# A change to a kernel

A Trainium2 kernel in Tile. Each change is traced through the code before it is run; then its result is given, and at the end why.

## The inputs

From the reference program:

~~~python
D_MODEL = 1024
BATCH = 1
SEQ = 256
DEPTH = 2
D_MIX = D_MODEL
D_RG = D_MIX // 2
RG_BLOCKS = 8
RG_BLOCK_W = D_RG // RG_BLOCKS
CONV_W = 4
RG_C = 8.0
GLA_HEADS = 4
GLA_VD = D_MIX - D_RG
GLA_KD = GLA_VD // 2
GLA_DK = GLA_KD // GLA_HEADS
GLA_DV = GLA_VD // GLA_HEADS
GLA_RANK = 16
GLA_TAU = 16.0
GLA_CHUNK = 64
D_IN = 2 * D_RG + 2 * GLA_KD + 2 * GLA_VD + GLA_RANK
D_FF = 2816
N_EXPERTS = 8
TOP_K = 2
N_DENSE = (DEPTH + 1) // 2
N_MOE = DEPTH // 2
EPS = 1e-6
kernel_name = "hybrid_rglru_gla_moe_adaln_trunk"
_drawn_inputs = setup_inputs
def setup_inputs(seed: int = 0) -> dict:
    key = jax.random.key(seed)
    ks = jax.random.split(key, 32)
    def nrm(k, shape, scale):
        return scale * jax.random.normal(k, shape, jnp.float32)
    a0 = jax.random.uniform(ks[13], (DEPTH, D_RG), jnp.float32, 0.9, 0.999)
    a_root = a0 ** (1.0 / RG_C)
    rg_lambda = jnp.log(a_root) - jnp.log1p(-a_root)
    return {
        "x": nrm(ks[0], (BATCH, SEQ, D_MODEL), 1.0),
        "c": nrm(ks[1], (BATCH, D_MODEL), 1.0),
        "ada_w": nrm(ks[2], (DEPTH, D_MODEL, 6 * D_MODEL), 0.5 * D_MODEL ** -0.5),
        "ada_b": nrm(ks[3], (DEPTH, 6 * D_MODEL), 0.01),
        "norm_mix_g": 1.0 + nrm(ks[4], (DEPTH, D_MODEL), 0.05),
        "norm_ffn_g": 1.0 + nrm(ks[5], (DEPTH, D_MODEL), 0.05),
        "w_in": nrm(ks[6], (DEPTH, D_MODEL, D_IN), D_MODEL ** -0.5),
        "rg_conv_w": nrm(ks[7], (DEPTH, CONV_W, D_RG), CONV_W ** -0.5),
        "rg_conv_b": nrm(ks[8], (DEPTH, D_RG), 0.01),
        "rg_wa": nrm(ks[9], (DEPTH, RG_BLOCKS, RG_BLOCK_W, RG_BLOCK_W), RG_BLOCK_W ** -0.5),
        "rg_ba": nrm(ks[10], (DEPTH, D_RG), 0.01),
        "rg_wx": nrm(ks[11], (DEPTH, RG_BLOCKS, RG_BLOCK_W, RG_BLOCK_W), RG_BLOCK_W ** -0.5),
        "rg_bx": nrm(ks[12], (DEPTH, D_RG), 0.01),
        "rg_lambda": rg_lambda,
        "gla_wg2": nrm(ks[14], (DEPTH, GLA_RANK, GLA_KD), GLA_RANK ** -0.5),
        "gla_bg": nrm(ks[15], (DEPTH, GLA_KD), 0.1),
        "gla_norm_g": 1.0 + nrm(ks[16], (DEPTH, GLA_DV), 0.05),
        "w_out": nrm(ks[17], (DEPTH, D_MIX, D_MODEL), D_MIX ** -0.5),
        "ffn_w1": nrm(ks[18], (N_DENSE, D_MODEL, D_FF), D_MODEL ** -0.5),
        "ffn_w3": nrm(ks[19], (N_DENSE, D_MODEL, D_FF), D_MODEL ** -0.5),
        "ffn_w2": nrm(ks[20], (N_DENSE, D_FF, D_MODEL), D_FF ** -0.5),
        "router_w": nrm(ks[21], (N_MOE, D_MODEL, N_EXPERTS), D_MODEL ** -0.5),
        "moe_w1": nrm(ks[22], (N_MOE, N_EXPERTS, D_MODEL, D_FF), D_MODEL ** -0.5),
        "moe_w3": nrm(ks[23], (N_MOE, N_EXPERTS, D_MODEL, D_FF), D_MODEL ** -0.5),
        "moe_w2": nrm(ks[24], (N_MOE, N_EXPERTS, D_FF, D_MODEL), D_FF ** -0.5),
        "final_g": 1.0 + nrm(ks[25], (D_MODEL,), 0.05),
    }
def setup_inputs(seed=0):
    import zlib
    import numpy as np
    out = dict(_drawn_inputs(seed))
    spreads = {}
    factors = {'rg_conv_b': 4.403, 'rg_ba': 64.0, 'rg_bx': 44.518, 'gla_bg': 3.915, 'gla_norm_g': 3.926}
    for name, (base, spread) in spreads.items():
        noise = np.random.default_rng([zlib.crc32(name.encode()), seed]).standard_normal(out[name].shape)
        drawn = base * np.exp(spread * noise) if base else spread * noise
        out[name] = __import__('jax').numpy.asarray(drawn.astype(out[name].dtype))
    for name, factor in factors.items():
        out[name] = (out[name] * factor).astype(out[name].dtype)
    return out
~~~

## The kernel

This version passes the check below. Parts that the changes do not touch are left out, as marked.

~~~python
from contextlib import ExitStack
import concourse.bass as bass
import concourse.tile as tile
from concourse import mybir
from concourse._compat import with_exitstack
from concourse.masks import make_identity
F32 = mybir.dt.float32
F32R = mybir.dt.float32r
BF16 = mybir.dt.bfloat16
I32 = mybir.dt.int32
AF = mybir.ActivationFunctionType
ALU = mybir.AluOpType
AX = mybir.AxisListType
PSUM = bass.MemoryType.PSUM
P = 128
H = 64
SEQ, D, DEPTH = 256, 1024, 2
NT = SEQ // P
KD = D // P
DFF = 2816
KF = DFF // P
NE = 8
EPS = 1e-6
TAU = 16.0
RAW_BUFS = 6
MORE = 4
AHEAD = 3
SPLIT_BUFS = 5
HOLD_N = {0: (1, 0, 0, 0, 3), "f": (0,), 1: (2, 0, 0, 0, 2)}
LATE_ADA = 0
X_AT = 0
AT_DENSE = 4
ON = ((False,), (False,), (True,), (True,), (True,), (True,), (False,), (False,), (False,), (True,))
FILLS = ((2, 1, 1, 1, 1, 1, 1, 1, 1, 2), (0, 0, 1, 3, 0, 0, 0, 0, 0, 0))
HOLD_E = (0, 1, 1, 1, 1)
WIDE = 3
Q = 32
TURNS = "000" + "110" * 18 + "10" * 6 + "111"
_COLS = {}
def _plan_cols():
    off = 0
    for name, n in (
        ("nmg", 16), ("nfg", 16), ("cT", 8), ("convw", 32), ("convb", 8), ("ba", 8),
        ("bx", 8), ("lam", 8), ("bg", 4), ("glag", 2), ("rw", 64), ("ab", 96),
    ):
        _COLS[name] = (off, n)
        off += n
    return off
NCOLS = _plan_cols()
# ... lines 50 to 71 left out
):
    nc = tc.nc
    pe, dve, act, pool = nc.tensor, nc.vector, nc.scalar, nc.gpsimd
    cst = ctx.enter_context(tc.tile_pool(name="cst", bufs=1))
    wk = ctx.enter_context(tc.tile_pool(name="wk", bufs=2))
    rawp = ctx.enter_context(tc.tile_pool(name="rawp", bufs=RAW_BUFS))
    splp = ctx.enter_context(tc.tile_pool(name="splp", bufs=SPLIT_BUFS))
    front = ctx.enter_context(ExitStack())
    pre = front.enter_context(tc.tile_pool(name="pre", bufs=1))
    psb = ctx.enter_context(tc.tile_pool(name="psb", bufs=2, space=PSUM))
    psm = ctx.enter_context(tc.tile_pool(name="psm", bufs=2, space=PSUM))
    banks = [front.enter_context(tc.tile_pool(name="psa", bufs=4, space=PSUM))]
    uid = [0]
    def nm(s):
        uid[0] += 1
        return f"{s}{uid[0]}"
    def pa():
        return banks[0].tile([P, 512], F32, tag="a", name=nm("pa"))
    def pb():
        return psb.tile([P, 512], F32, tag="b", name=nm("pb"))
    def pm():
        return psm.tile([P, 512], F32, tag="m", name=nm("pm"))
    def const(shape, dt, name, pl=cst):
        return pl.tile(shape, dt, tag=name, name=name)
    BANKS = (pm, pm, pa, pa)
    pools = [rawp]
    once = []
    last_load = []
    def slot():
        if once:
            pl = once.pop(0)
        else:
            pl = pools.pop(0)
            pools.append(pl)
        if callable(pl):
            return pl()
        return pl.tile([P, 2048], F32, tag="raw", name=nm("raw"))
    def load(ap):
        t = slot()
        last_load[:] = [nc.sync.dma_start(t[:], ap)]
        return t
    def split(src, n=1024):
        hi = splp.tile([P, 1024], F32R, tag="whi", name=nm("whi"))
        lo = splp.tile([P, 1024], F32R, tag="wlo", name=nm("wlo"))
        with ExitStack() as order:
            if holds:
                for i in holds.pop(0):
                    order.enter_context(tc.issue_after(i.ins))
            act.activation(hi[:, :n], src, AF.Copy)
            dve.tensor_tensor(lo[:, :n], src, hi[:, :n].bitcast(F32), op=ALU.subtract)
        return hi, lo
    holds = []
    def hold(*plan):
        holds[:] = [behind for n, *behind in plan for _ in range(n)]
    def mm3(ps, l_hi, l_lo, r_hi, r_lo, first, last):
        pe.matmul(ps, l_hi, r_hi, start=first, stop=False)
        pe.matmul(ps, l_hi, r_lo, start=False, stop=False)
        return pe.matmul(ps, l_lo, r_hi, start=False, stop=last)
# ... lines 130 to 132 left out
    def col(name, i, n=1):
        o = _COLS[name][0] + i
        return cv[:, o:o + n]
# ... lines 136 to 180 left out
    def transpose(o, i):
        return pe.transpose(o, i, ident[:i.shape[0], :i.shape[0]])
    gate_m = const([P, D], F32, "gate_m", pre)
    gate_f = const([P, D], F32, "gate_f")
# ... lines 185 to 188 left out
    def ada(layer, kind, on_dve=True, bank=pb):
        n = ("sh_m", "sc_m", "gt_m", "sh_f", "sc_f", "gt_f").index(kind)
        is_gate = kind[:2] == "gt"
        acc = pre.tile([P, D], F32, tag="acc", name=nm("acc"))
# ... lines 193 to 229 left out
        else:
# ... lines 231 to 237 left out
            row = wk.tile([P, 512], F32, tag="s", name=nm("row"))
# ... lines 239 to 243 left out
            m = cst.tile([P, KD], F32, tag=f"{kind}{layer}", name=f"{kind}{layer}")
# ... lines 245 to 255 left out
    def put(*slices):
        queue.extend([g, 4] for g in slices)
    def left():
        return sum(n for _, n in queue)
    def fill(n):
        while queue and queue[0][1] == 0:
            next(queue.pop(0)[0])
        for _ in range(n):
            todo = [q for q in queue if q[1] > 0]
            if not todo:
                break
            next(todo[0][0])
            todo[0][1] -= 1
    def rest():
        fill(left())
        fill(0)
    sums = {}
    def square(t, c):
        if c == 0:
            sums[t] = wk.tile([P, 2], F32, tag=f"ss{t}", name=nm("ss"))
        junk = wk.tile([P, 512], F32, tag="s", name=nm("junk"))
        act.activation(junk[:], xs[:, t, c * 512:(c + 1) * 512], AF.Square, accum_out=sums[t][:, c:c + 1])
    def rms(t):
        ss = sums[t]
        rs = wk.tile([P, 1], F32, tag=f"rs{t}", name=nm("rs"))
        dve.tensor_scalar(rs[:], ss[:, 0:1], ss[:, 1:2], D * EPS, op0=ALU.add, op1=ALU.add)
        pool.tensor_tensor(rs[:], rs[:], mhalf[:, 0:1], op=ALU.pow)
        return rs
    def norm(kind, layer, h_hi, h_lo, alone=False):
        turned = []
        def block(t, c):
# ... lines 287 to 290 left out
            dg = pre.tile([P, P], F32, tag=f"dg{t}", name=nm("dg"))
# ... lines 292 to 299 left out
        def modulate():
            a, b = mod["sc_" + kind, layer], mod["sh_" + kind, layer]
            marks = []
            for j in range(4):
                tv = turned[j][:].rearrange("p (k t) -> p k t", k=2)
                h = pre.tile([P, 2, SEQ], F32, tag="h32", name=nm("h32"), bufs=2)
# ... lines 306 to 316 left out
    def wide(tag):
        return pre.tile([P, KD, SEQ], F32R, tag=tag, name=nm(tag))
    def load_fill(ap, n):
        t = load(ap)
        fill(n)
        return t
    def stationary_pair(ps, unit, h_hi, h_lo):
        parts = [split(unit[:, 0:1024]), split(unit[:, 1024:2048])]
        pv = ps.rearrange("p (b t) -> p b t", b=2)
        for b in range(2):
            for k in range(KD):
                hi, lo = parts[k // 4]
                o = (k % 4) * 256 + b * P
                wh, wl = hi[:, o:o + P], lo[:, o:o + P]
                pe.matmul(pv[:, b, :], wh, h_hi[:, k, :], start=(k == 0), stop=False)
                pe.matmul(pv[:, b, :], wh, h_lo[:, k, :], start=False, stop=False)
                pe.matmul(pv[:, b, :], wl, h_hi[:, k, :], start=False, stop=(k == KD - 1))
        return pv
    def residual(units, l_hi, l_lo, gate, block, n_fill=0, keep=0):
        acc = [[pb(), pb()], [pa(), pa()]]
        n = 2 * len(units)
        def add(k0, parts, t, c):
            for i, (hi, lo) in enumerate(parts):
                k = k0 + i
                last = mm3(acc[t][c][:], l_hi[:, k, t * P:(t + 1) * P], l_lo[:, k, t * P:(t + 1) * P],
                           hi[:, c * 512:(c + 1) * 512], lo[:, c * 512:(c + 1) * 512], k == 0, k == n - 1)
            return last
        def parts_of(u):
            w = load(units[u])
            if left() > keep:
                fill(n_fill)
            return [split(w[:, i * 1024:(i + 1) * 1024]) for i in range(2)]
# ... lines 349 to 353 left out
        parts = parts_of(len(units) - 2) + parts_of(len(units) - 1)
        for t in range(NT):
            for c in range(2):
                last = add(n - 4, parts, t, c)
                s = slice(c * 512, (c + 1) * 512)
                y = pre.tile([P, 512], F32, tag="y", name=nm("y"), bufs=2)
# ... lines 360 to 363 left out
    def mixer(layer, fills, h_hi, h_lo, after_norm, next_block):
        with (tc.tile_pool(name=f"mix{layer}", bufs=1) as mp,
              tc.tile_pool(name=f"mid{layer}", bufs=1, side="right", reuse_waits="tile") as md):
            def mt(shape, name, dt=F32):
                return (mp if name in ("ee", "ur") else md).tile(shape, dt, tag=name, name=f"{name}{layer}")
# ... lines 369 to 402 left out
            def chunks(t):
                return t.rearrange("p b (c i) -> p (b c) i", i=64)
# ... lines 405 to 483 left out
            for h in range(2):
                dve.copy_predicated(st[:, h], cmask[:].unsqueeze(1).to_broadcast([P, 4, P]),
                                    sc[h][:].rearrange("p (n i) -> p n i", n=4))
            def natural(u0, dst, func):
                ps = [pa(), pa()]
                for i in range(2):
# ... lines 490 to 501 left out
            vg = cst.tile([P, NT, D], F32, tag="xn", name=nm("vg"))
# ... lines 503 to 572 left out
    def dense(layer, per_unit, h_hi, h_lo, next_block):
        fill(AT_DENSE)
        with tc.tile_pool(name="ffn", bufs=1) as fp:
            a_hi = fp.tile([P, KF, SEQ], F32R, tag="a_hi", name="a_hi")
            a_lo = fp.tile([P, KF, SEQ], F32R, tag="a_lo", name="a_lo")
            for u in range(11):
                p1, p3 = pa(), pa()
                stationary_pair(p1[:], load(f1[u]), h_hi, h_lo)
                s = wk.tile([P, 512], F32, tag="s", name=nm("s"))
# ... lines 582 to 592 left out
    def router_set():
        layer = DEPTH - 1
        A, B = mod["sc_f", layer], mod["sh_f", layer]
# ... lines 596 to 605 left out
    def router_block():
        rwa, lb = ready["rwa"], ready["lb"]
        l = const([P, NT, NE], F32, "l")
        xT = cst.tile([P, KD, SEQ], F32, tag="xn", name="xT")
# ... lines 610 to 634 left out
    def experts():
        A, B = mod["sc_f", DEPTH - 1], mod["sh_f", DEPTH - 1]
        l, rss = ready["l"], ready["rss"]
        front.close()
        banks[:] = [ctx.enter_context(tc.tile_pool(name=n, bufs=b, space=PSUM, reuse_waits="tile"))
                    for n, b in (("psi", 3), ("pso", 1))]
        ep = ctx.enter_context(tc.tile_pool(name="moe", bufs=1, reuse_waits="tile"))
        def et(shape, name, dt=F32, bufs=1):
            return ep.tile(shape, dt, tag=name, name=nm(name), bufs=bufs)
        more = ctx.enter_context(tc.tile_pool(name="more", bufs=MORE, side="right", reuse_waits="tile"))
        first = ctx.enter_context(ExitStack())
        ahead = first.enter_context(tc.tile_pool(name="ahead", bufs=AHEAD, side="right", reuse_waits="tile"))
        once.extend([ahead] * AHEAD + [more] * MORE + [rawp] * RAW_BUFS)
        once.append(lambda: cst.tile([P, 2048], F32, tag="xn", name=nm("raw")))
        once.append(lambda: et([P, 2048], "big"))
        pools[:] = [more] * MORE + [rawp] * RAW_BUFS
        t_hi, t_lo = et([P, NT, D], "t_hi", F32R), et([P, NT, D], "t_lo", F32R)
        tri8 = et([P, NE, NE], "tri8")
        pool.memset(tri8[:], 1.0)
        pool.affine_select(tri8[:], tri8[:], pattern=[[1, NE], [-1, NE]], compare_op=ALU.is_gt, fill=0.0,
                           base=0, channel_multiplier=0)
        gt_, eq_ = et([P, NT, NE, NE], "gt_"), et([P, NT, NE, NE], "eq_")
        le = l[:].unsqueeze(3).to_broadcast([P, NT, NE, NE])
        lj = l[:].unsqueeze(2).to_broadcast([P, NT, NE, NE])
        dve.tensor_tensor(eq_[:], lj, le, op=ALU.is_equal)
        dve.tensor_tensor(eq_[:], eq_[:], tri8[:].unsqueeze(1).to_broadcast([P, NT, NE, NE]), op=ALU.mult)
        dve.tensor_tensor(gt_[:], lj, le, op=ALU.is_gt)
        dve.tensor_tensor(gt_[:], gt_[:], eq_[:], op=ALU.add)
        rank = et([P, NT, NE], "rank")
        dve.tensor_reduce(rank[:], gt_[:], axis=AX.X, op=ALU.add)
        sel = et([P, NT, NE], "sel")
        dve.tensor_scalar(sel[:], rank[:], 2.0, None, op0=ALU.is_lt)
# ... lines 667 to 687 left out
        pe.matmul(pv[:, 1, :], tri[:], selb[:, 1, :], start=False, stop=True)
        pos = et([P, NT, NE], "pos")
        dve.scalar_tensor_tensor(pos[:], pv, 1.0, sel[:], op0=ALU.add, op1=ALU.mult)
        iota_i = et([P, 2, P], "h32", I32, bufs=2)[:, 0, :]
        pool.iota(iota_i, pattern=[[1, P]], base=1, channel_multiplier=0)
        iota = et([P, P], "iota")
        dve.tensor_copy(iota[:], iota_i)
        def turned(oh, dt):
            tp = pm()
            tv = tp[:, :SEQ].rearrange("p (t s) -> p t s", t=NT)
            for t in range(NT):
                transpose(tv[:, t, :], oh[:, t, :].bitcast(F32))
            o = et([P, NT, P], "oht", dt, bufs=4)
            act.activation(o[:], tv, AF.Copy)
            return o
        idx_i = et([P, NE], "idx_i", I32)
# ... lines 704 to 710 left out
        placed, ids = {}, {}
        def by_place(src, name):
            o = et([P, NE], name)
            m, eq = placed["m"], placed["eq"]
            dve.tensor_tensor(eq[:], m[:], src.unsqueeze(1).to_broadcast(sq), op=ALU.mult)
            dve.tensor_reduce(o[:], eq[:], axis=AX.X, op=ALU.add)
            return o
        def place(behind):
# ... lines 719 to 722 left out
            m, eq = (ep.tile(sq, F32, tag=n_, name=nm(n_)) for n_ in ("pm_", "pe_"))
# ... lines 724 to 737 left out
            return last
        def place_rest():
            for name, src in (("pos", pos), ("gates", gates)):
                placed[name] = [by_place(src[:, t, :], f"{name}_p{t}") for t in range(NT)]
            over_f = by_place(placed["cnt"][:], "over_f")
            dve.tensor_tensor(over_f[:], over_f[:], cap[:], op=ALU.is_gt)
            over = et([P, NE + 1], "over", I32)
            dve.tensor_copy(over[:, :NE], over_f[:])
            most = et([P, 1], "most")
            dve.tensor_reduce(most[:], over_f[:], axis=AX.X, op=ALU.max)
            dve.tensor_copy(over[:, NE:], most[:])
            past = et([P, NT, NE], "past")
            for t in range(NT):
                dve.tensor_tensor(past[:, t, :], placed["pos"][t][:], cap[:], op=ALU.subtract)
            placed.update(past=past, over=over)
        def of_place(w_, p, u):
            if p and p not in ids:
                with tc.issue_after(last_load[0].ins):
                    ids[p] = nc.values_load(placed["number"][0:1, p:p + 1], engines=(mybir.EngineType.SP,),
                                            min_val=0, max_val=NE - 1)
            return w_[0, u] if p == 0 else w_[bass.ds(ids[p], 1), u].rearrange("o p n -> (o p) n")
        def wide_place(p):
            return p < WIDE
        def slots(p):
            return P if wide_place(p) else H if p < NE - 1 else Q
        def gate_of(p, t):
            return (gates[:, t, 0:1] if p == 0 else placed["gates"][t][:, p:p + 1])
        xe = {}
        def prepare(places):
            oh = et([P, NT, 2, P], "oh", F32R)
            at = {}
            for i, p in enumerate(places):
                n = slots(p)
                lo_ = i * P + (0 if i else P - n)
                at[p] = lo_, lo_ + n
                for t in range(NT):
                    slot_of = pos[:, t, 0:1] if p == 0 else placed["pos"][t][:, p:p + 1]
                    if wide_place(p):
                        ohi = dve.tensor_scalar(oh[:, t, i, :], iota[:], slot_of, None, op0=ALU.is_equal)
                    else:
                        ohi = dve.tensor_scalar(oh[:, t, i, :].rearrange("p (i s) -> p i s", s=n),
                                                iota[:, :n].unsqueeze(1).to_broadcast([P, P // n, n]), slot_of, None,
# ... lines 780 to 801 left out
            for k in range(0, KD, 2):
                gp = pm()
                gv = gp[:, :2 * n].rearrange("p (k s) -> p k s", k=2)
                for kk in range(2):
                    for i, src in enumerate((t_hi, t_lo)):
                        for t in range(NT):
                            pe.matmul(gv[:, kk, :], src[:, t, (k + kk) * P:(k + kk + 1) * P],
                                      oh[:, t].rearrange("p i s -> p (i s)")[:, base:end],
                                      start=(i + t == 0), stop=(i + t == NT))
                for p in places:
                    r = slice(at[p][0] - base, at[p][1] - base)
                    x_hi, x_lo = xs_of[p]
                    dst = et([P, 2, P], "h32", bufs=2)[:] if wide_place(p) else x_hi[:, k:k + 2, :]
                    for kk in range(2):
                        ai = act.activation(dst[:, kk, :], gv[:, kk, r], AF.Identity,
                                            bias=B[:, k + kk:k + kk + 1], scale=A[:, k + kk:k + kk + 1])
                    if not wide_place(p):
                        continue
                    dve.tensor_copy(x_hi[:, k:k + 2, :], dst)
                    di = dve.tensor_tensor(x_lo[:, k:k + 2, :], dst, x_hi[:, k:k + 2, :].bitcast(F32),
                                           op=ALU.subtract)
                    marks.append((ai, di))
            if places[0] == 0:
                hold((HOLD_E[0],), (HOLD_E[1], expd, numbered), *((n_, *m) for n_, m in zip(HOLD_E[2:], marks)))
            for i, p in enumerate(places):
                xe[p] = (*xs_of[p], turned(oh[:, :, i, :], F32R))
        aa = {}
        def turn(p, c, a):
            n = 4 if c < 5 else 2
            tp = pm()
            tv = tp[:].rearrange("p (b s) -> p b s", b=4)
            for b in range(n):
                ti = transpose(tv[:, b, :], a[:, b * P:(b + 1) * P])
            o = slice(4 * c, 4 * c + n)
            if not aa:
                first.close()
                ap_ = ctx.enter_context(tc.tile_pool(name="inner", bufs=1, side="right", reuse_waits="tile"))
                aa["pool"] = ap_
            if c == 0 and wide_place(p):
                for h in ("a_hi", "a_lo"):
                    aa[h] = aa["pool"].tile([P, KF, P], F32R, tag=h, name=nm(h))
            if not wide_place(p):
                m = slots(p)
                if c == 0:
                    aa["a_n"] = et([P, KF, m], "big")
                g = wk.tile([P, 4, m], F32, tag="s", name=nm("g"))
                if m == H:
                    act.activation(g[:, :n, :], tv[:, :n, :H], AF.Silu)
                    dve.tensor_tensor(aa["a_n"][:, o, :], g[:, :n, :], tv[:, :n, H:], op=ALU.mult)
                    return
                both = wk.tile([P, 4, 2, m], F32, tag="s", name=nm("q"))
                tq = tv.rearrange("p b (i j s) -> p b i j s", i=2, j=2)
                act.activation(both[:, :n], tq[:, :n, :, 0, :], AF.Copy)
                dve.tensor_tensor(both[:, :n], both[:, :n], tq[:, :n, :, 1, :], op=ALU.add)
                ai = act.activation(g[:, :n, :], both[:, :n, 0, :], AF.Silu)
                di = dve.tensor_tensor(aa["a_n"][:, o, :], g[:, :n, :], both[:, :n, 1, :], op=ALU.mult)
                aa["late"] = ti, ai, di
                return
            a_hi, a_lo = aa["a_hi"], aa["a_lo"]
            aa["last"] = act.activation(a_hi[:, o, :], tv[:, :n, :], AF.Copy)
            dve.tensor_tensor(a_lo[:, o, :], tv[:, :n, :], a_hi[:, o, :].bitcast(F32), op=ALU.subtract)
        def inner_narrow(p, c):
            x_n = xe[p][0]
            m = slots(p)
            js = H // m
            ps = pa()
            n = 512 if c < 5 else 256
            nk = 4 if c < 5 else KD
            for h in range(KD // nk):
                w1, w3 = (load(of_place(w_, p, 2 * c + h)) for w_ in (m1, m3))
                for kk in range(nk):
                    k = nk * h + kk
                    for i, w in enumerate((w1, w3)):
                        r = H * i + m * (k % js)
                        pe.matmul(ps[r:r + m, :n], x_n[:, k, :], w[:, kk * n:(kk + 1) * n],
                                  start=(k < js), stop=(k >= KD - js))
            a = wk.tile([P, 512], F32, tag="s", name=nm("s"))
            act.activation(a[:, :n], ps[:, :n], AF.Copy)
            return a
        def inner(e, c):
            if not wide_place(e):
                return inner_narrow(e, c)
            x_hi, x_lo, _ = xe[e]
            p1, p3 = pa(), pa()
            if c < 5:
                n = 512
                for h in range(2):
                    for ps, w_ in ((p1, m1), (p3, m3)):
                        w = load(of_place(w_, e, 2 * c + h))
                        for j in range(2):
                            hi, lo = split(w[:, j * 1024:(j + 1) * 1024])
                            for kk in range(2):
                                k = 4 * h + 2 * j + kk
                                mm3(ps[:], x_hi[:, k, :], x_lo[:, k, :], hi[:, kk * 512:(kk + 1) * 512],
                                    lo[:, kk * 512:(kk + 1) * 512], k == 0, k == KD - 1)
            else:
                n = 256
                for ps, w_ in ((p1, m1), (p3, m3)):
                    w = load(of_place(w_, e, 10))
                    for j in range(2):
                        hi, lo = split(w[:, j * 1024:(j + 1) * 1024])
                        for kk in range(4):
                            k = 4 * j + kk
                            mm3(ps[:, :n], x_hi[:, k, :], x_lo[:, k, :], hi[:, kk * n:(kk + 1) * n],
                                lo[:, kk * n:(kk + 1) * n], k == 0, k == KD - 1)
            a = wk.tile([P, 512], F32, tag="s", name=nm("s"))
            act.activation(a[:, :n], p1[:, :n], AF.Silu)
            dve.tensor_tensor(a[:, :n], a[:, :n], p3[:, :n], op=ALU.mult)
            return a
        def outer(e, units, acc):
            if not wide_place(e):
                m = slots(e)
                js = H // m
                acc = acc or banks[1].tile([P, 512], F32, tag="o", name=nm("po"))
                for u in units:
                    w = load(of_place(m2, e, u))
                    for i in range(2):
                        k = 2 * u + i
                        for c in range(2):
                            r = H * c + m * (k % js)
                            pe.matmul(acc[r:r + m, :], aa["a_n"][:, k, :],
                                      w[:, i * 1024 + c * 512:i * 1024 + (c + 1) * 512],
                                      start=(k < js), stop=(k >= KF - js))
                return acc
            acc = acc or [pb(), pb()]
            def add(k, part, c):
                s = slice(c * 512, (c + 1) * 512)
                mm3(acc[c][:], aa["a_hi"][:, k, :], aa["a_lo"][:, k, :], part[0][:, s], part[1][:, s],
                    k == 0, k == KF - 1)
            for u in units:
                w = load(of_place(m2, e, u))
                parts = [split(w[:, i * 1024:(i + 1) * 1024]) for i in range(2)]
                if u < 10:
                    for i in range(2):
                        for c in range(2):
                            add(2 * u + i, parts[i], c)
                else:
                    for c in range(2):
                        for i in range(2):
                            add(2 * u + i, parts[i], c)
            return acc
        def scatter(e, acc):
            oht = xe[e][2]
            ob = cst.tile([P, NT, D], F32R, tag="xn", name=nm("ob"))
            def parts(i, src, gate):
                o_hi, o_lo = ob[:, i, 0:512], ob[:, i, 512:1024]
                o = wk.tile([P, 512], F32, tag="s", name=nm("o"))
                dve.tensor_tensor(o[:], src, gate, op=ALU.mult)
                act.activation(o_hi, o[:], AF.Copy)
                dve.tensor_tensor(o_lo, o[:], o_hi.bitcast(F32), op=ALU.subtract)
                return o_hi, o_lo
            def add(c, t, sp):
                s = slice(c * 512, (c + 1) * 512)
                dve.scalar_tensor_tensor(xs[:, t, s], sp[:], gate_of(e, t), xs[:, t, s], op0=ALU.mult, op1=ALU.add)
            if wide_place(e):
                for c in range(2):
                    o_hi, o_lo = parts(c, acc[c][:], gate_f[:, c * 512:(c + 1) * 512])
                    for t in range(NT):
                        sp = pm()
                        pe.matmul(sp[:], oht[:, t, :], o_hi, start=True, stop=False)
                        pe.matmul(sp[:], oht[:, t, :], o_lo, start=False, stop=True)
                        add(c, t, sp)
                return
            o_hi, o_lo = parts(0, acc[:], aa["gate_n"][:])
            for t in range(NT):
                sp = [b() for b in ((pa, pa) if t and e == NE - 1 else (pm, pm))]
                for i, o in enumerate((o_hi, o_lo)):
                    for c in range(2):
                        r = slice(H * c, H * c + H)
                        pe.matmul(sp[c][:], oht[r, t, :], o[r], start=(i == 0), stop=(i == 1))
                for c in range(2):
                    add(c, t, sp[c])
        def gate_halves(behind):
            gn = aa["gate_n"] = et([P, 512], "gate_n")
            with tc.issue_after(behind.ins):
                for i in range(2):
                    r = slice(H * i, H * i + H)
                    act.activation(gn[r], gate_f[r, i * 512:(i + 1) * 512], AF.Copy)
        def last_gain():
            fgt = aa["pool"].tile([P, NT, D], F32, tag="a_lo", name="fgt")
            act.dma_start(fgt[:, 0, :], fg.to_broadcast([P, D]))
            act.activation(fgt[:, 1, :], fgt[:, 0, :], AF.Copy, scale=32.0)
            aa["fgt"] = fgt[:, 1, :]
        def steps(p):
            for c in range(6):
                a = inner(p, c)
                def rest_of(c=c, a=a):
                    turn(p, c, a)
                    if p == 0 and c == 1:
                        place_rest()
                        gate_halves(aa["last"])
                        prepare((WIDE, WIDE + 1))
                    if c == 5 and wide_place(p) and p + 1 < WIDE:
                        prepare((p + 1,))
                    if c == 5 and not wide_place(p) and (p - WIDE) % 2 and p + 1 < NE:
                        prepare(tuple(range(p + 1, min(p + 3, NE))))
                yield rest_of
            acc = None
            for units in ((0, 1, 2, 3), (4, 5, 6, 7), (8, 9, 10)):
                acc = outer(p, units, acc)
                def rest_of(u=units[-1], acc=acc):
                    if u == 10:
                        scatter(p, acc)
                        if p == WIDE - 1:
                            last_gain()
                yield rest_of
        def all_steps(places):
            for p in places:
                yield from steps(p)
        prepare((0,))
        streams = [all_steps(range(WIDE)), all_steps(range(WIDE, NE))]
        left_over = None
        for i in map(int, TURNS):
            rest_of = next(streams[i])
            if left_over:
                left_over()
            left_over = rest_of
        left_over()
        fgt = aa["fgt"]
        fin = et([P, NT, D], "big")
        def last_norm():
            for t in range(NT):
                for c in range(2):
                    square(t, c)
                rs = rms(t)
                dve.scalar_tensor_tensor(fin[:, t, :], xs[:, t, :], rs[:], fgt, op0=ALU.mult, op1=ALU.mult)
                nc.sync.dma_start(out[t * P:(t + 1) * P, :], fin[:, t, :])
        last_norm()
        with ExitStack() as order:
            for i in (*aa["late"], last_load[0]):
                order.enter_context(tc.issue_after(i.ins))
            flag = nc.values_load(placed["over"][0:1, NE:NE + 1], min_val=0, max_val=1)
        with tc.If(flag > 0):
            for e in range(NE):
                mine = nc.values_load(placed["over"][0:1, e:e + 1], min_val=0, max_val=1)
                with tc.If(mine > 0):
                    oh = et([P, NT, P], "oh")
                    for t in range(NT):
                        dve.tensor_scalar(oh[:, t, :], iota[:], placed["past"][:, t, e:e + 1], None, op0=ALU.is_equal)
                    h = et([P, KD, P], "x_hi")
                    for q in range(2):
                        gp = pm()
                        gv = gp[:].rearrange("p (k s) -> p k s", k=4)
                        for kk in range(4):
                            k = 4 * q + kk
                            for i, src in enumerate((t_hi, t_lo)):
                                for t in range(NT):
                                    pe.matmul(gv[:, kk, :], src[:, t, k * P:(k + 1) * P].bitcast(F32), oh[:, t, :],
                                              start=(i + t == 0), stop=(i + t == NT))
                        for kk in range(4):
                            k = 4 * q + kk
                            act.activation(h[:, k, :], gv[:, kk, :], AF.Identity, bias=B[:, k:k + 1], scale=A[:, k:k + 1])
                    oht = turned(oh, F32)
                    aT = aa["pool"].tile([P, KF, P], F32, tag="a_hi", name=nm("aT"))
                    for c in range(6):
                        n = 512 if c < 5 else 256
                        nk = 4 if c < 5 else 8
                        p1, p3 = pa(), pa()
                        for hh in range(KD // nk):
                            for ps, w_ in ((p1, m1), (p3, m3)):
                                w = load(of_place(w_, e, 2 * c + hh))
                                for kk in range(nk):
                                    k = nk * hh + kk
                                    pe.matmul(ps[:, :n], h[:, k, :], w[:, kk * n:(kk + 1) * n],
                                              start=(k == 0), stop=(k == KD - 1))
                        a = wk.tile([P, 512], F32, tag="s", name=nm("s"))
                        act.activation(a[:, :n], p1[:, :n], AF.Silu)
                        dve.tensor_tensor(a[:, :n], a[:, :n], p3[:, :n], op=ALU.mult)
                        nb = n // P
                        tp = pm()
                        tv = tp[:].rearrange("p (b s) -> p b s", b=4)
                        for b in range(nb):
                            transpose(tv[:, b, :], a[:, b * P:(b + 1) * P])
                        act.activation(aT[:, 4 * c:4 * c + nb, :], tv[:, :nb, :], AF.Copy)
                    acc = [pb(), pb()]
                    for u in range(11):
                        w = load(of_place(m2, e, u))
                        for i in range(2):
                            k = 2 * u + i
                            for c in range(2):
                                pe.matmul(acc[c][:], aT[:, k, :], w[:, i * 1024 + c * 512:i * 1024 + (c + 1) * 512],
                                          start=(k == 0), stop=(k == KF - 1))
                    for c in range(2):
                        s = slice(c * 512, (c + 1) * 512)
                        o = wk.tile([P, 512], F32, tag="s", name=nm("oo"))
                        dve.tensor_tensor(o[:], acc[c][:], gate_f[:, s], op=ALU.mult)
                        for t in range(NT):
                            sp = pm()
                            pe.matmul(sp[:], oht[:, t, :], o[:], start=True, stop=True)
                            dve.scalar_tensor_tensor(xs[:, t, s], sp[:], gate_of(e, t), xs[:, t, s],
                                                     op0=ALU.mult, op1=ALU.add)
            last_norm()
    def fresh(kind, layer, alone=False):
        hs[kind, layer] = wide("wide_hi"), wide("wide_lo")
        return norm(kind, layer, *hs[kind, layer], alone)
# ... lines 1097 to 1116 left out
    def cols8(v):
        v = v.reshape(-1, P)
        return v.T
    def k_units(w, cols):
        w = w.reshape(KD, P, -1, 256)
        return w.transpose(2, 1, 0, 3).reshape(-1, P, 2048)
    def half_units(w):
        w = w.reshape(2, 4, P, -1, 512)
        return w.transpose(3, 0, 2, 1, 4).reshape(-1, P, 2048)
    def row_units(w):
        return w.reshape(-1, 2, P, 1024).transpose(0, 2, 1, 3).reshape(-1, P, 2048)
# ... lines 1128 to 1134 left out
    def win_units(w):
        return np.concatenate([
            k_units(w[:, 0:512], 512),
            k_units(w[:, 1280:1536], 256),
            k_units(w[:, 1024:1280], 256),
            half_units(w[:, 1536:2048]),
            k_units(w[:, 512:1024], 512),
            half_units(w[:, 2048:2560]),
        ])
    def moe_units(w):
        return np.concatenate([half_units(w[:, :2560]), k_units(w[:, 2560:], 256)])
# ... lines 1146 to 1164 left out
def kernel(**inputs):
# ... lines 1166 to 1173 left out
    for name, a in laid.items():
        arrays[f"in_{name}_dram"] = a
        args.append(nc.dram_tensor(f"in_{name}_dram", a.shape, _mybir.dt.from_np(a.dtype), kind="ExternalInput").ap())
    args.append(nc.dram_tensor("out_0_dram", (SEQ, D), F32, kind="ExternalOutput").ap())
# ... lines 1178 to 1182 left out
~~~

## The check

Each version is built for the chip and then run in the instruction-level simulator with its race detector on. The run must end, and the outputs must be finite and agree with the reference within bounds. A version can fail by a data race, a semaphore race, a deadlock, NaN or inf, wrong values, a read of memory that it has not written, or a refusal by the build. The simulator fills memory that was never written with NaN and refuses most reads of bytes that still belong to an earlier tile. Tile gives a tile its slot at its first write; tiles of one tag take their slots in the order in which the code first writes them, while other ready work may be reordered; a deadlock over slots is found when the kernel is built. The race detector takes semaphore waits and drains, with what follows from them, as order. Queue order serves between TensorE's matmuls and transposes, except in the row-tile case below; on another engine it does not order a compute instruction's write after an earlier compute instruction's read, whatever the distance. It also counts as data races, when nothing orders them, two engines on one PSUM bank and 32-partition quadrant, reads included; two matmuls from different row tiles of one tiling mode into one bank and quadrant; and two Pool instructions in which different Q7 cores both read or both write the same 16 partitions, the cores being counted from each operand's start partition. A wait on an engine's compute instruction covers its earlier compute instructions. Most reads of SBUF or PSUM bytes last written under another tensor's name are refused, padding included.

## Change 1, to the kernel above

~~~diff
--- before.py
+++ after.py
@@ -23,8 +23,7 @@
 EPS = 1e-6
 TAU = 16.0
 RAW_BUFS = 6
-MORE = 4
-AHEAD = 3
+MORE = 7
 SPLIT_BUFS = 5
 HOLD_N = {0: (1, 0, 0, 0, 3), "f": (0,), 1: (2, 0, 0, 0, 2)}
 LATE_ADA = 0
@@ -35,7 +34,7 @@
 HOLD_E = (0, 1, 1, 1, 1)
 WIDE = 3
 Q = 32
-TURNS = "000" + "110" * 18 + "10" * 6 + "111"
+TURNS = "00000" + "110" * 28 + "10" * 3 + "1"
 _COLS = {}
 def _plan_cols():
     off = 0
@@ -95,14 +94,10 @@
         return pl.tile(shape, dt, tag=name, name=name)
     BANKS = (pm, pm, pa, pa)
     pools = [rawp]
-    once = []
     last_load = []
     def slot():
-        if once:
-            pl = once.pop(0)
-        else:
-            pl = pools.pop(0)
-            pools.append(pl)
+        pl = pools.pop(0)
+        pools.append(pl)
         if callable(pl):
             return pl()
         return pl.tile([P, 2048], F32, tag="raw", name=nm("raw"))
@@ -642,18 +637,13 @@
         def et(shape, name, dt=F32, bufs=1):
             return ep.tile(shape, dt, tag=name, name=nm(name), bufs=bufs)
         more = ctx.enter_context(tc.tile_pool(name="more", bufs=MORE, side="right", reuse_waits="tile"))
-        first = ctx.enter_context(ExitStack())
-        ahead = first.enter_context(tc.tile_pool(name="ahead", bufs=AHEAD, side="right", reuse_waits="tile"))
-        once.extend([ahead] * AHEAD + [more] * MORE + [rawp] * RAW_BUFS)
-        once.append(lambda: cst.tile([P, 2048], F32, tag="xn", name=nm("raw")))
-        once.append(lambda: et([P, 2048], "big"))
-        pools[:] = [more] * MORE + [rawp] * RAW_BUFS
+        pools[:] = [more] * MORE + [rawp] * RAW_BUFS + [lambda: cst.tile([P, 2048], F32, tag="xn", name=nm("raw"))]
         t_hi, t_lo = et([P, NT, D], "t_hi", F32R), et([P, NT, D], "t_lo", F32R)
         tri8 = et([P, NE, NE], "tri8")
         pool.memset(tri8[:], 1.0)
         pool.affine_select(tri8[:], tri8[:], pattern=[[1, NE], [-1, NE]], compare_op=ALU.is_gt, fill=0.0,
                            base=0, channel_multiplier=0)
-        gt_, eq_ = et([P, NT, NE, NE], "gt_"), et([P, NT, NE, NE], "eq_")
+        gt_, eq_ = et([P, NT, NE, NE], "oht", bufs=4), et([P, NT, NE, NE], "oht", bufs=4)
         le = l[:].unsqueeze(3).to_broadcast([P, NT, NE, NE])
         lj = l[:].unsqueeze(2).to_broadcast([P, NT, NE, NE])
         dve.tensor_tensor(eq_[:], lj, le, op=ALU.is_equal)
@@ -688,7 +678,7 @@
         pe.matmul(pv[:, 1, :], tri[:], selb[:, 1, :], start=False, stop=True)
         pos = et([P, NT, NE], "pos")
         dve.scalar_tensor_tensor(pos[:], pv, 1.0, sel[:], op0=ALU.add, op1=ALU.mult)
-        iota_i = et([P, 2, P], "h32", I32, bufs=2)[:, 0, :]
+        iota_i = et([P, 2, P], "oht", I32, bufs=4)[:, 0, :]
         pool.iota(iota_i, pattern=[[1, P]], base=1, channel_multiplier=0)
         iota = et([P, P], "iota")
         dve.tensor_copy(iota[:], iota_i)
@@ -764,7 +754,7 @@
             return (gates[:, t, 0:1] if p == 0 else placed["gates"][t][:, p:p + 1])
         xe = {}
         def prepare(places):
-            oh = et([P, NT, 2, P], "oh", F32R)
+            oh = et([P, NT, 2, P], "ob", F32R)
             at = {}
             for i, p in enumerate(places):
                 n = slots(p)
@@ -811,7 +801,7 @@
                 for p in places:
                     r = slice(at[p][0] - base, at[p][1] - base)
                     x_hi, x_lo = xs_of[p]
-                    dst = et([P, 2, P], "h32", bufs=2)[:] if wide_place(p) else x_hi[:, k:k + 2, :]
+                    dst = wk.tile([P, 2, P], F32, tag="s", name=nm("h"))[:] if wide_place(p) else x_hi[:, k:k + 2, :]
                     for kk in range(2):
                         ai = act.activation(dst[:, kk, :], gv[:, kk, r], AF.Identity,
                                             bias=B[:, k + kk:k + kk + 1], scale=A[:, k + kk:k + kk + 1])
@@ -825,41 +815,32 @@
                 hold((HOLD_E[0],), (HOLD_E[1], expd, numbered), *((n_, *m) for n_, m in zip(HOLD_E[2:], marks)))
             for i, p in enumerate(places):
                 xe[p] = (*xs_of[p], turned(oh[:, :, i, :], F32R))
-        aa = {}
+        aa, inners = {}, {}
         def turn(p, c, a):
             n = 4 if c < 5 else 2
             tp = pm()
             tv = tp[:].rearrange("p (b s) -> p b s", b=4)
             for b in range(n):
                 ti = transpose(tv[:, b, :], a[:, b * P:(b + 1) * P])
-            o = slice(4 * c, 4 * c + n)
-            if not aa:
-                first.close()
-                ap_ = ctx.enter_context(tc.tile_pool(name="inner", bufs=1, side="right", reuse_waits="tile"))
-                aa["pool"] = ap_
-            if c == 0 and wide_place(p):
-                for h in ("a_hi", "a_lo"):
-                    aa[h] = aa["pool"].tile([P, KF, P], F32R, tag=h, name=nm(h))
             if not wide_place(p):
                 m = slots(p)
-                if c == 0:
-                    aa["a_n"] = et([P, KF, m], "big")
+                inners[p, c] = a_n = et([P, 4, m], "a_n", bufs=2)
                 g = wk.tile([P, 4, m], F32, tag="s", name=nm("g"))
                 if m == H:
                     act.activation(g[:, :n, :], tv[:, :n, :H], AF.Silu)
-                    dve.tensor_tensor(aa["a_n"][:, o, :], g[:, :n, :], tv[:, :n, H:], op=ALU.mult)
+                    dve.tensor_tensor(a_n[:, :n, :], g[:, :n, :], tv[:, :n, H:], op=ALU.mult)
                     return
                 both = wk.tile([P, 4, 2, m], F32, tag="s", name=nm("q"))
                 tq = tv.rearrange("p b (i j s) -> p b i j s", i=2, j=2)
                 act.activation(both[:, :n], tq[:, :n, :, 0, :], AF.Copy)
                 dve.tensor_tensor(both[:, :n], both[:, :n], tq[:, :n, :, 1, :], op=ALU.add)
                 ai = act.activation(g[:, :n, :], both[:, :n, 0, :], AF.Silu)
-                di = dve.tensor_tensor(aa["a_n"][:, o, :], g[:, :n, :], both[:, :n, 1, :], op=ALU.mult)
+                di = dve.tensor_tensor(a_n[:, :n, :], g[:, :n, :], both[:, :n, 1, :], op=ALU.mult)
                 aa["late"] = ti, ai, di
                 return
-            a_hi, a_lo = aa["a_hi"], aa["a_lo"]
-            aa["last"] = act.activation(a_hi[:, o, :], tv[:, :n, :], AF.Copy)
-            dve.tensor_tensor(a_lo[:, o, :], tv[:, :n, :], a_hi[:, o, :].bitcast(F32), op=ALU.subtract)
+            inners[p, c] = a_hi, a_lo = [et([P, 4, P], h, F32R, bufs=2) for h in ("a_hi", "a_lo")]
+            aa["last"] = act.activation(a_hi[:, :n, :], tv[:, :n, :], AF.Copy)
+            dve.tensor_tensor(a_lo[:, :n, :], tv[:, :n, :], a_hi[:, :n, :].bitcast(F32), op=ALU.subtract)
         def inner_narrow(p, c):
             x_n = xe[p][0]
             m = slots(p)
@@ -908,7 +889,9 @@
             act.activation(a[:, :n], p1[:, :n], AF.Silu)
             dve.tensor_tensor(a[:, :n], a[:, :n], p3[:, :n], op=ALU.mult)
             return a
-        def outer(e, units, acc):
+        def outer(e, c, acc):
+            units = range(2 * c, min(2 * c + 2, 11))
+            inn = inners.pop((e, c))
             if not wide_place(e):
                 m = slots(e)
                 js = H // m
@@ -919,14 +902,14 @@
                         k = 2 * u + i
                         for c in range(2):
                             r = H * c + m * (k % js)
-                            pe.matmul(acc[r:r + m, :], aa["a_n"][:, k, :],
+                            pe.matmul(acc[r:r + m, :], inn[:, k % 4, :],
                                       w[:, i * 1024 + c * 512:i * 1024 + (c + 1) * 512],
                                       start=(k < js), stop=(k >= KF - js))
                 return acc
             acc = acc or [pb(), pb()]
             def add(k, part, c):
                 s = slice(c * 512, (c + 1) * 512)
-                mm3(acc[c][:], aa["a_hi"][:, k, :], aa["a_lo"][:, k, :], part[0][:, s], part[1][:, s],
+                mm3(acc[c][:], inn[0][:, k % 4, :], inn[1][:, k % 4, :], part[0][:, s], part[1][:, s],
                     k == 0, k == KF - 1)
             for u in units:
                 w = load(of_place(m2, e, u))
@@ -942,9 +925,9 @@
             return acc
         def scatter(e, acc):
             oht = xe[e][2]
-            ob = cst.tile([P, NT, D], F32R, tag="xn", name=nm("ob"))
-            def parts(i, src, gate):
-                o_hi, o_lo = ob[:, i, 0:512], ob[:, i, 512:1024]
+            def parts(src, gate):
+                ob = et([P, 2, 512], "ob", F32R)
+                o_hi, o_lo = ob[:, 0, :], ob[:, 1, :]
                 o = wk.tile([P, 512], F32, tag="s", name=nm("o"))
                 dve.tensor_tensor(o[:], src, gate, op=ALU.mult)
                 act.activation(o_hi, o[:], AF.Copy)
@@ -955,14 +938,14 @@
                 dve.scalar_tensor_tensor(xs[:, t, s], sp[:], gate_of(e, t), xs[:, t, s], op0=ALU.mult, op1=ALU.add)
             if wide_place(e):
                 for c in range(2):
-                    o_hi, o_lo = parts(c, acc[c][:], gate_f[:, c * 512:(c + 1) * 512])
+                    o_hi, o_lo = parts(acc[c][:], gate_f[:, c * 512:(c + 1) * 512])
                     for t in range(NT):
                         sp = pm()
                         pe.matmul(sp[:], oht[:, t, :], o_hi, start=True, stop=False)
                         pe.matmul(sp[:], oht[:, t, :], o_lo, start=False, stop=True)
                         add(c, t, sp)
                 return
-            o_hi, o_lo = parts(0, acc[:], aa["gate_n"][:])
+            o_hi, o_lo = parts(acc[:], aa["gate_n"][:])
             for t in range(NT):
                 sp = [b() for b in ((pa, pa) if t and e == NE - 1 else (pm, pm))]
                 for i, o in enumerate((o_hi, o_lo)):
@@ -978,33 +961,34 @@
                     r = slice(H * i, H * i + H)
                     act.activation(gn[r], gate_f[r, i * 512:(i + 1) * 512], AF.Copy)
         def last_gain():
-            fgt = aa["pool"].tile([P, NT, D], F32, tag="a_lo", name="fgt")
-            act.dma_start(fgt[:, 0, :], fg.to_broadcast([P, D]))
-            act.activation(fgt[:, 1, :], fgt[:, 0, :], AF.Copy, scale=32.0)
-            aa["fgt"] = fgt[:, 1, :]
+            fgt = et([P, D], "x_lo")
+            act.dma_start(fgt[:], fg.to_broadcast([P, D]))
+            act.activation(fgt[:], fgt[:], AF.Copy, scale=32.0)
+            aa["fgt"] = fgt[:]
         def steps(p):
-            for c in range(6):
-                a = inner(p, c)
-                def rest_of(c=c, a=a):
-                    turn(p, c, a)
-                    if p == 0 and c == 1:
-                        place_rest()
-                        gate_halves(aa["last"])
-                        prepare((WIDE, WIDE + 1))
-                    if c == 5 and wide_place(p) and p + 1 < WIDE:
-                        prepare((p + 1,))
-                    if c == 5 and not wide_place(p) and (p - WIDE) % 2 and p + 1 < NE:
-                        prepare(tuple(range(p + 1, min(p + 3, NE))))
-                yield rest_of
             acc = None
-            for units in ((0, 1, 2, 3), (4, 5, 6, 7), (8, 9, 10)):
-                acc = outer(p, units, acc)
-                def rest_of(u=units[-1], acc=acc):
-                    if u == 10:
-                        scatter(p, acc)
-                        if p == WIDE - 1:
-                            last_gain()
-                yield rest_of
+            for c in range(7):
+                if c < 6:
+                    a = inner(p, c)
+                    def rest_of(c=c, a=a):
+                        turn(p, c, a)
+                        if p == 0 and c == 1:
+                            place_rest()
+                            gate_halves(aa["last"])
+                            prepare((WIDE, WIDE + 1))
+                        if c == 5 and wide_place(p) and p + 1 < WIDE:
+                            prepare((p + 1,))
+                        if c == 5 and not wide_place(p) and (p - WIDE) % 2 and p + 1 < NE:
+                            prepare(tuple(range(p + 1, min(p + 3, NE))))
+                    yield rest_of
+                if c:
+                    acc = outer(p, c - 1, acc)
+                    def rest_of(c=c, acc=acc):
+                        if c == 6:
+                            scatter(p, acc)
+                            if p == WIDE - 1:
+                                last_gain()
+                    yield rest_of
         def all_steps(places):
             for p in places:
                 yield from steps(p)
@@ -1018,7 +1002,7 @@
             left_over = rest_of
         left_over()
         fgt = aa["fgt"]
-        fin = et([P, NT, D], "big")
+        fin = cst.tile([P, NT, D], F32, tag="xn", name="fin")
         def last_norm():
             for t in range(NT):
                 for c in range(2):
@@ -1035,7 +1019,7 @@
             for e in range(NE):
                 mine = nc.values_load(placed["over"][0:1, e:e + 1], min_val=0, max_val=1)
                 with tc.If(mine > 0):
-                    oh = et([P, NT, P], "oh")
+                    oh = et([P, NT, P], "ob")
                     for t in range(NT):
                         dve.tensor_scalar(oh[:, t, :], iota[:], placed["past"][:, t, e:e + 1], None, op0=ALU.is_equal)
                     h = et([P, KD, P], "x_hi")
@@ -1052,7 +1036,7 @@
                             k = 4 * q + kk
                             act.activation(h[:, k, :], gv[:, kk, :], AF.Identity, bias=B[:, k:k + 1], scale=A[:, k:k + 1])
                     oht = turned(oh, F32)
-                    aT = aa["pool"].tile([P, KF, P], F32, tag="a_hi", name=nm("aT"))
+                    acc = [pb(), pb()]
                     for c in range(6):
                         n = 512 if c < 5 else 256
                         nk = 4 if c < 5 else 8
@@ -1072,15 +1056,15 @@
                         tv = tp[:].rearrange("p (b s) -> p b s", b=4)
                         for b in range(nb):
                             transpose(tv[:, b, :], a[:, b * P:(b + 1) * P])
-                        act.activation(aT[:, 4 * c:4 * c + nb, :], tv[:, :nb, :], AF.Copy)
-                    acc = [pb(), pb()]
-                    for u in range(11):
-                        w = load(of_place(m2, e, u))
-                        for i in range(2):
-                            k = 2 * u + i
-                            for c in range(2):
-                                pe.matmul(acc[c][:], aT[:, k, :], w[:, i * 1024 + c * 512:i * 1024 + (c + 1) * 512],
-                                          start=(k == 0), stop=(k == KF - 1))
+                        aT = et([P, 4, P], "a_hi", bufs=2)
+                        act.activation(aT[:, :nb, :], tv[:, :nb, :], AF.Copy)
+                        for u in range(2 * c, min(2 * c + 2, 11)):
+                            w = load(of_place(m2, e, u))
+                            for i in range(2):
+                                k = 2 * u + i
+                                for q in range(2):
+                                    pe.matmul(acc[q][:], aT[:, k % 4, :], w[:, i * 1024 + q * 512:i * 1024 + (q + 1) * 512],
+                                              start=(k == 0), stop=(k == KF - 1))
                     for c in range(2):
                         s = slice(c * 512, (c + 1) * 512)
                         o = wk.tile([P, 512], F32, tag="s", name=nm("oo"))
~~~

### Trace

1. Hunks in diff order.
 - `MORE` 4 to 7, `AHEAD` removed.
 - New `TURNS`.
 - `slot()` loses `once` and always rotates `pools`.
 - `pools[:]` becomes 7 `more`, 6 `rawp` and a lambda on `cst` tag "xn". Pool "ahead" goes.
 - `gt_`, `eq_`, `iota_i` move to tag "oht" (4 slots).
 - `oh` in `prepare` moves to tag "ob" (1 slot). The wide `dst` moves to `wk` tag "s" (2 slots).
 - `turn` writes per-chunk tiles "a_n", "a_hi", "a_lo" (2 slots each), kept in `inners`. Pool "inner" and tag "big" go.
 - `outer` takes one chunk `c` and indexes `k % 4`.
 - `scatter` takes "ob" per half.
 - `fgt` moves to "x_lo".
 - `steps` interleaves inner and outer.
 - `fin` moves to `cst` "xn".
 - The fallback uses "ob", a two-slot "a_hi", and `acc` taken before the chunks.

2. `TURNS` against the generators. `steps` yields 6 inner and 6 outer parts, 12 per place. Stream 0 needs 36 and stream 1 needs 60. Zeros are 5+28+3 = 36 and ones are 56+3+1 = 60, so no `next` runs past its end.

3. Is `inners[p, c]` set before `outer` pops it? A place goes inner0, inner1, outer0, inner2, outer1, and so on up to inner5, outer4, outer5. Each `rest_of` runs after the following `next`. First trips: after inner1, `turn(0,0)` runs, and outer0 pops it. After outer0, `turn(0,1)` runs with `prepare((3,4))`. Then come inner2 and outer1. Turn 6 is the first "1" and needs `xe[3]`, which exists since turn 3. Last: inner5, `turn(5)`, outer4, outer5. At most two chunks are live and there are two slots. Closed.

4. Chunk indices. `units = range(2*c, min(2*c+2, 11))`: c=0 gives k 0..3; c=2 gives k 8..11, `k % 4` 0..3; c=5 gives u=10, k 20 and 21, indices 0 and 1. `turn` writes `:n` with n=2 at c=5. Exactly the written blocks are read. The start and stop flags still use the global `k`.

5. PSUM holding. A wide `acc` holds both "b" banks from outer0 to `scatter`, and the next wide place's outer0 comes after that. A narrow `acc` holds the one "o" bank from the 3rd to the 12th yield, and the next place takes it at its own 3rd. The Trainium skill's PSUM page says a `first_mm` clears the bits of the whole bank on the quadrants it writes. Other groups interleaved meanwhile lie in banks "a" and "m", so a longer-open accumulator keeps its bits.

6. Do four "oht" slots suffice? Let g number the "110" groups. `prepare((1,))` falls at g=5, where 0, 3, 4, 1 are live. `prepare((5,6))` falls at g=11, where 1, 4, 5, 6 are live. `prepare((2,))` falls at g=17, where 1, 5, 6, 2 are live. `prepare((7,))` falls at g=23, where 2, 6, 7 are live. Never five. In the printed lines `gt_` ends at the `rank` reduce, `eq_` at the add and `iota_i` at the copy; lines 667 to 687 are left out.

7. Tag "s" with two slots. In the wide `prepare`, each `dst` is read by the copy and the subtraction of its own k, then released. Another stream's `a` may hold the other slot; one slot is enough for the four k trips in sequence. For place 7, `both` and `g` together may need the slot of a pending `a`. That `a` is released by its transposes, which need only a "m" bank and can be scheduled earlier. No cycle is found there.

8. Tag "ob" with one slot. `prepare`'s `oh` ends with its transposes and matmuls. In the wide `scatter`, c=1 waits for the four matmuls of c=0, and nothing in c=0 waits for c=1. The slot is 4096 bytes, covering `oh` at 2048. Closed.

9. Space. The right side was 4 x 8192 plus the larger of 24576 and 22528, which is 57344; now it is 7 x 8192 = 57344. In "moe", 8192+2048+512+512+2048 = 13312 leaves and 8192+2048+4096 = 14336 comes, so growth is 1024 bytes. The whole total cannot be formed, as several allocations are left out.

10. `fgt` in "x_lo": [P, 1024] F32 is 4096 bytes, written by the DMA and scaled in place before its reads. The fallback takes "x_hi", not "x_lo", so `fgt` may stay live through it. The `acc` pair of the fallback holds the "b" banks while its chunks use "a" and "m"; no clash.

11. Tag "xn" while `fin` lives. `cst` has `bufs=1`, so "xn" is one slot. The new line is `fin = cst.tile([P, NT, D], F32, tag="xn", name="fin")`. It is first written in the first `last_norm()`, before the `If`. The second `last_norm()` at the end of `with tc.If(flag > 0)` writes the same `fin[:, t, :]` and sends it out. So the last accessor of `fin` is the very end of the `If` body, and its release comes after that.

12. Does anything take "xn" between these two calls? In the fallback, `load(...)` calls `slot()`, which does `pools.pop(0)` and appends. `pools` still has 14 entries, one of them the lambda on `cst` "xn"; no printed line removes it. One expert's body loads 5 x 4 + 2 = 22 inner units and 11 outer units, 33 in all. Any 14 successive loads meet the lambda once, so every expert body asks for "xn" at least twice, whatever the phase. Before the change the lambda stood only in `once`, used a single time, and `fin` sat in "big", which the later rotation never touched.

13. Can this wait be met? The raw tile in "xn" is first written by a DMA that needs `fin` released. `fin` is released only after the second `last_norm()`. That reads `xs`, whose `scalar_tensor_tensor` adds in the fallback take `sp`, from `o`, from `acc`, from matmuls on that raw tile. The chain closes on itself. Reordering cannot help, as every link is a data dependency or the single slot. The branch being untaken at run time does not matter either, since slots are assigned for all instructions when the kernel is built.

14. In the main loop the same lambda is harmless: each raw "xn" tile ends with its splits or matmuls, and `fin` is first written after all of them.

15. Weighing. The schedule, chunk tiles, "oht", "s" and "ob" all close on the printed lines. The cycle between `fin` and the fallback's raw tile on "xn" holds on every schedule and is met at the build. An out-of-space refusal from the extra 1024 bytes is only possible. The forecast is a deadlock over slots found at the build.

Verdict before the run: it deadlocks (chance of passing: 5 in 100).

### Result

The version deadlocked.

~~~text
DeadlockException: Deadlock detected!
Tile raw1701_9122 (needed by I-9060, BassTileConditionalBlock from kernel.py::1021) is waiting for a slot of tag 'xn' of pool 'cst' (bufs=1); all of that tag's slots are held by fin_9010.
If the tiles on a line above must be live at the same time, raise bufs= for their tag or give some of them another tag.
  line 1162, in kernel: with _tile.TileContext(nc, schedule_with_timeline_sim=True) as tc:
~~~

## Trying a fix

Steps 11 to 13 found this fault. The message names `raw1701_9122`, needed by I-9060, waiting for the single 'xn' slot that `fin_9010` holds; the repair must keep the "xn" lambda out of the fallback's rotation only.

~~~diff
--- before.py
+++ after.py
@@ -1016,4 +1016,5 @@
                 order.enter_context(tc.issue_after(i.ins))
             flag = nc.values_load(placed["over"][0:1, NE:NE + 1], min_val=0, max_val=1)
+        pools[:] = [more] * MORE + [rawp] * RAW_BUFS
         with tc.If(flag > 0):
             for e in range(NE):
~~~

After the first `last_norm()` every fallback `load` takes one of 13 slots in `more` and `rawp`, so nothing asks for "xn" while `fin` lives, and no slot is added. The main loop keeps its 14 slots. In the fallback "ob", "x_hi", "oht", two "a_hi" slots and both "b" banks are each released by reads that need none of them again. What remains is a race or a slot cycle behind the left-out lines, which seems less likely than a pass. Chance of passing: 85 in 100.

The patched version passed the check.

The run confirms that the fallback no longer asks for "xn" while `fin` lives, and that no second fault showed behind the deadlock; the patched version was not run on a chip. The patch cures the fault. It gives up only the fourteenth load slot inside the `If`, and the main loop keeps all 14. The same line could stand just before `fin = cst.tile(...)`. No run tested any hunk alone.

## Why change 1 failed

The rule comes from the message: tiles of one tag that must be live at the same time need more `bufs` or another tag. `fin` stays live from the first `last_norm()` to the one that ends the `If` block, so with one slot its tag must not be asked for in between.

Before the change the lambda stood only in `once`, was popped a single time, and `fin` sat in "big" of the "moe" pool.

On a chip. The build stops while the instructions are being ordered, so no program exists and nothing reaches a chip.

The trace in hindsight. Steps 11 to 13 decided it and hold: one "xn" slot, `fin` live across the `If`, and the lambda still rotating in the fallback. Recounted: 7 + 6 + 1 = 14 entries and 20 + 2 + 11 = 33 loads per body, at least two on "xn".

Step 6 rested partly on left-out lines 667 to 687, and step 9 could form no whole total. The pass of the patched version settles the doubts about space, "oht", "s" and "ob" as far as this check goes, since it keeps all of those edits.

To carry over. When a change adds a tile tag to a rotating list of load buffers, and a long-lived tile is moved to the same one-slot tag, check every later load that still uses the list, those inside a conditional block included, against that tile's last use.
